# A change to a kernel

A Trainium2 kernel in raw Bass. Each change is traced through the code before it is run; then its result is given, and at the end why.

## The inputs

From the reference program:

~~~python
D_MODEL = 1024
BATCH = 1
SEQ = 512
DEPTH = 1
DEC_BATCH = 1
DEC_SEQ = 32
PAST_LEN = 256
CHUNK = 64
EPS = 1e-6
NEG = -1e30
N_HEADS_A = 16
N_KV_A = 4
GROUP_A = N_HEADS_A // N_KV_A
HEAD_DIM_A = D_MODEL // N_HEADS_A
WINDOW = 128
WIN_CHUNKS = WINDOW // CHUNK
BAND = (WIN_CHUNKS + 1) * CHUNK
N_HEADS_B = 4
DV_B = D_MODEL // N_HEADS_B
DK_B = DV_B // 2
GATE_RANK = 16
GATE_TAU = 16.0
GLA_BLOCK = 16
D_FF = (((8 * D_MODEL + 2) // 3 + 255) // 256) * 256
WA_Q = N_HEADS_A * HEAD_DIM_A
WA_KV = N_KV_A * HEAD_DIM_A
WB_K = N_HEADS_B * DK_B
WB_V = N_HEADS_B * DV_B
SPLIT_SIZES = (WA_Q, WA_KV, WA_KV, WB_K, WB_K, WB_V, WB_V, GATE_RANK, D_MODEL, D_MODEL)
SPLIT_POINTS = tuple(int(v) for v in np.cumsum(SPLIT_SIZES)[:-1])
P_IN = int(sum(SPLIT_SIZES))
kernel_name = "hybrid_swa_sink_gla_stream_step"
_drawn_inputs = setup_inputs
def setup_inputs(seed: int = 0) -> dict:
    key = jax.random.key(seed)
    ks = jax.random.split(key, 20)
    nrm = lambda k, shape, s: jax.random.normal(k, shape, jnp.float32) * s
    L = min(WINDOW, PAST_LEN)
    return {
        "x_prompt": nrm(ks[0], (BATCH, SEQ, D_MODEL), 1.0),
        "x_sample": nrm(ks[1], (DEC_BATCH, DEC_SEQ, D_MODEL), 1.0),
        "cache_swa_k": nrm(ks[2], (DEPTH, DEC_BATCH, L, N_KV_A, HEAD_DIM_A), 1.0),
        "cache_swa_v": nrm(ks[3], (DEPTH, DEC_BATCH, L, N_KV_A, HEAD_DIM_A), 1.0),
        "state_gla": nrm(ks[4], (DEPTH, DEC_BATCH, N_HEADS_B, DK_B, DV_B), 0.5),
        "w_in": nrm(ks[5], (DEPTH, D_MODEL, P_IN), D_MODEL ** -0.5),
        "w_a2": nrm(ks[6], (DEPTH, GATE_RANK, WB_K), GATE_RANK ** -0.5),
        "b_a": nrm(ks[7], (DEPTH, WB_K), 0.1),
        "g_q": 1.0 + nrm(ks[8], (DEPTH, HEAD_DIM_A), 0.02),
        "g_k": 1.0 + nrm(ks[9], (DEPTH, HEAD_DIM_A), 0.02),
        "sinks": nrm(ks[10], (DEPTH, N_HEADS_A), 0.5),
        "g_ob": 1.0 + nrm(ks[11], (DEPTH, DV_B), 0.02),
        "w_out": nrm(ks[12], (DEPTH, D_MODEL, D_MODEL), D_MODEL ** -0.5),
        "g_mix": 1.0 + nrm(ks[13], (DEPTH, D_MODEL), 0.02),
        "g_ffn": 1.0 + nrm(ks[14], (DEPTH, D_MODEL), 0.02),
        "w_gate": nrm(ks[15], (DEPTH, D_MODEL, D_FF), D_MODEL ** -0.5),
        "w_up": nrm(ks[16], (DEPTH, D_MODEL, D_FF), D_MODEL ** -0.5),
        "w_down": nrm(ks[17], (DEPTH, D_FF, D_MODEL), D_FF ** -0.5),
    }
def setup_inputs(seed=0):
    import zlib
    import numpy as np
    out = dict(_drawn_inputs(seed))
    spreads = {}
    factors = {'g_q': 40.533, 'sinks': 200.0, 'g_ob': 8.0, 'g_ffn': 4.048}
    for name, (base, spread) in spreads.items():
        noise = np.random.default_rng([zlib.crc32(name.encode()), seed]).standard_normal(out[name].shape)
        drawn = base * np.exp(spread * noise) if base else spread * noise
        out[name] = __import__('jax').numpy.asarray(drawn.astype(out[name].dtype))
    for name, factor in factors.items():
        out[name] = (out[name] * factor).astype(out[name].dtype)
    return out
~~~

## The kernel

This version passes the check below. Parts that the changes do not touch are left out, as marked.

~~~python
from contextlib import ExitStack
import numpy as np
import concourse.bass as bass
from concourse import mybir
F32 = mybir.dt.float32
F32R = mybir.dt.float32r
I32 = mybir.dt.int32
ALU = mybir.AluOpType
ACT = mybir.ActivationFunctionType
P = 128
D = 1024
SEQ = 512
DEC = 32
T = SEQ + DEC
TH = T // 2
KC = D // P
EPS = 1e-6
NEG = -1e30
HEADS_A, KV_A, HD = 16, 4, 64
CHUNK, WINDOW = 64, 128
HEADS_B, DK, DV = 4, 128, 256
RANK = 16
TAU = 16.0
FF = 2816
O_QA, O_KA, O_VA = 0, 1024, 1280
O_QB, O_KB, O_VB, O_RB = 1536, 2048, 2560, 3584
# ... lines 27 to 32 stand in the diff
SJ = NJ - 1
ROWS_ACT, ROWS_DVE = (0, 2, 4), (1, 3)
SCALE_ACT, SCALE_DVE = (0, 2), (1, 3, 4)
def input_tiles():
    tiles = [("a1", 0, [(O_A1, P)])]
    for h in range(HEADS_B):
        tiles += [("kB", h, [(O_KB + h * DK, P)]), ("qB", h, [(O_QB + h * DK, P)])]
        tiles += [("vB", 2 * h + f, [(O_VB + h * DV + f * P, P)]) for f in range(2)]
    tiles += [("kA", i, [(O_KA + i * P, P)]) for i in range(2)]
    tiles += [("vA", i, [(O_VA + i * P, P)]) for i in range(2)]
    tiles += [("qA", 4 * u + i, [(O_QA + (8 * u + i) * HD, HD), (O_QA + (8 * u + 4 + i) * HD, HD)])
              for u in range(2) for i in range(4)]
# ... lines 45 to 48 left out
IN_TILES = input_tiles()
N_IN = len(IN_TILES)
TILE_OF = {(kind, i): n for n, (kind, i, _) in enumerate(IN_TILES)}
OUT0 = N_IN
FF_GROUPS = [8, 8, 6]
GU0, DN0 = [], []
_n = OUT0 + KC
for _m in FF_GROUPS:
    GU0.append(_n)
    DN0.append(_n + 2 * _m)
    _n += 2 * _m + KC
N_TILES = _n
N_SMALL = 7
# ... lines 62 to 67 stand in the diff
NU = len(UNITS)
NB = 4
LAG_T, LAG_V = 3, 4
UNIT0 = TILE_OF["ga", 1]
EARLY = 3
KEYS_OUT = TILE_OF["qA", 2]
BIAS0 = TILE_OF["qA", 1]
def gla_tile(h, step):
    return 7 + 4 * h + (0, 1, 1, 2)[step]
def gate_tile(h):
    return 1 + h // 2
GLA_INPUTS = [4 * h + (4 if h else 3) for h in range(HEADS_B)]
GLA_FINISH = [n + (2 if h == HEADS_B - 1 else 1) for h, n in enumerate(GLA_INPUTS)]
def norm_order():
    order = []
    for n in range(N_IN + 1):
        if n >= 1 and IN_TILES[n - 1][0] in ("kA", "qA"):
            order.append(("post", n - 1))
# ... lines 86 to 89 left out
    g, j, par = UNITS[u]
    heads = (4 * g + par, 4 * g + 2 + par)
    lo = P if j == 0 else 0
    hi = P + DEC if j == SJ else 2 * P
    return g, j, par, heads, TOK[j][1], lo, hi
def mixer_program(nc, x_prompt, x_sample, cache_k, cache_v, state, w_in, w_a2, b_a, g_q, g_k, sinks,
                  g_ob, w_out, g_mix, g_ffn, w_gate, w_up, w_down,
                  y_prompt, y_sample, nk_p, nv_p, ns_p, nk_s, nv_s, ns_s):
    with ExitStack() as ctx:
        def sem(name):
            return ctx.enter_context(nc.semaphore(name))
        def tensor(where, name, shape, dt=F32):
# ... lines 102 to 110 stand in the diff
        param = tensor(ctx, "param", [P, 24])
        eps = tensor(ctx, "eps", [P, 1])
        one = tensor(ctx, "one", [P, 1])
        sinkb = tensor(ctx, "sinkb", [P, HEADS_A])
        dist = tensor(ctx, "dist", [P, 2 * P])
        sq = tensor(ctx, "sq", [P, 2, T])
        rs = tensor(ctx, "rs", [P, T])
        rt = tensor(ctx, "rt", [P, T])
        rv = tensor(ctx, "rv", [P, T])
        G_MIX, G_FFN, B_A, G_OB, G_Q, G_K = 0, 8, 16, 20, 22, 23
        mix = ExitStack()
        obT = tensor(mix, "obT", [P, KC, T])
# ... lines 123 to 128 left out
        gla = ExitStack()
# ... lines 130 to 138 left out
        CB = tensor(gla, "CB", [P, HEADS_B, NJ, P + 1])
# ... lines 140 to 155 left out
        gla.close()
        att_mem = ExitStack()
# ... lines 158 to 171 left out
        att_mem.close()
        early = ExitStack()
        e_hi = tensor(early, "e_hi", [P, EARLY, T], F32R)
        e_lo = tensor(early, "e_lo", [P, EARLY, T], F32R)
        early.close()
        rows = ExitStack()
        ffn_work = ExitStack()
# ... lines 179 to 183 left out
        rows.close()
        tensor(ffn_work, "gap_rows", [P, 2 * KC, T])
        ft = tensor(ffn_work, "ft", [P, 2, T])
        fs = tensor(ffn_work, "fs", [P, 2, T])
        fa = tensor(ffn_work, "fa", [P, 2, T])
        fg = tensor(ffn_work, "fg", [P, 2, T])
        ytok = tensor(ffn_work, "ytok", [P, 2, NJ, P])
        ffn_work.close()
        mix.close()
        f_mem = ExitStack()
        f_hi = tensor(f_mem, "f_hi", [P, KC, T], F32R)
        f_lo = tensor(f_mem, "f_lo", [P, KC, T], F32R)
        f_mem.close()
        G = [ctx.enter_context(nc.psum_tensor(f"G{s}", [P, 2 * 512], F32)) for s in range(2)]
        X = [ctx.enter_context(nc.psum_tensor(f"X{s}", [P, 2 * 512], F32)) for s in range(2)]
        XB = [X[b // 2][:, 512 * (b % 2):512 * (b % 2) + 512] for b in range(4)]
        TURNED = [X[0], X[1], G[1]]
# ... lines 201 to 204 left out
        wload = [sem(f"wload{r}") for r in range(RING)]
        w_split = sem("w_split")
        pool_step = sem("pool_step")
        gemm_done = sem("gemm_done")
        set_free = [sem("set_free0"), sem("set_free1")]
# ... lines 210 to 213 left out
        hi_done = sem("hi_done")
# ... lines 215 to 273 left out
        silu_ok = sem("silu_ok")
        fs_ok = sem("fs_ok")
        fr_ok = sem("fr_ok")
        mid_hi_ok = sem("mid_hi_ok")
# ... lines 278 to 281 left out
        block = ctx.enter_context(nc.Block())
        @block.sync
        def _(sp):
            def load_rows(js):
                for j in js:
                    t0, nt = TOK[j]
                    src = x_sample[0] if j == SJ else x_prompt[0, t0:t0 + nt, :]
                    sp.dma_start(xtok[0:nt, j, :], src).then_inc(in_x[j], 16)
            load_rows(range(NJ))
            def twice(g):
                return g.unsqueeze(1).broadcast_to([1, 2, HD])
            for dst, src in [
                    (prow[G_MIX:G_MIX + 8, :], g_mix[0].rearrange("(r n) -> r n", n=P)),
                    (prow[G_FFN:G_FFN + 8, :], g_ffn[0].rearrange("(r n) -> r n", n=P)),
                    (prow[B_A:B_A + 4, :], b_a[0].rearrange("(r n) -> r n", n=P)),
                    (prow[G_OB:G_OB + 2, :], g_ob[0].rearrange("(r n) -> r n", n=P)),
                    (prow[G_Q:G_Q + 1, :].rearrange("r (a n) -> r a n", a=2), twice(g_q)),
                    (prow[G_K:G_K + 1, :].rearrange("r (a n) -> r a n", a=2), twice(g_k)),
                    (srow[:, :], sinks)]:
                sp.dma_start(dst, src).then_inc(in_small, 16)
            for n, (_kind, _i, runs) in enumerate(IN_TILES):
                if n == 1:
# ... lines 304 to 314 stand in the diff
                    for dst, src in [(wa2[:, :], w_a2[0]),
                                     (kc_tok[:, :], cache_k[0, 0].rearrange("t h d -> t (h d)")),
                                     (vc[:, :], cache_v[0, 0].rearrange("t h d -> t (h d)")),
                                     (Sin[:, :, :], state[0, 0].rearrange("h k v -> k h v"))]:
                        sp.dma_start(dst, src).then_inc(in_caches, 16)
# ... lines 320 to 328 stand in the diff
            sp.wait_ge(pt_done, NU)
            load_rows(range(NJ))
            stream(OUT0 + RING, KC // RING - 1, lambda i, t: block_of(w_out, 0, KC, (i + 1) * (RING * P) + t * P))
            f0 = 0
            for g, m in enumerate(FF_GROUPS):
                stream(GU0[g], 2 * m // RING, lambda i, t: block_of(
                    (w_gate, w_up)[t % 2], 0, KC, i * (2 * P) + (f0 + t // 2) * P))
                stream(DN0[g], KC // RING, lambda i, t: block_of(
                    w_down, f0 * P, m, i * (RING * P) + t * P), kc=m)
                f0 += m
        @block.gpsimd
        def _(pool):
            pool.memset(ident[:, :], 0.0).then_inc(pool_step, 1)
            pool.memset(cmask[:, :], 1.0).then_inc(pool_step, 1)
            pool.wait_ge(pool_step, 2)
            pool.affine_select(out=ident[:, :], in_=ident[:, :], compare_op=ALU.not_equal, fill=1.0,
                               base=0, pattern=[[-1, P]], channel_multiplier=1).then_inc(const_pool, 1)
            pool.iota(dist[:, :], pattern=[[-1, 2 * P]], base=P, channel_multiplier=1,
                      allow_small_or_imprecise_dtypes=True).then_inc(const_pool, 1)
            pool.affine_select(out=cmask[:, :], in_=cmask[:, :], compare_op=ALU.is_ge, fill=0.0,
                               base=0, pattern=[[1, P]], channel_multiplier=-1).then_inc(pool_step, 1)
            pool.wait_ge(pool_step, 3)
# ... lines 351 to 369 stand in the diff
                for b in range(2):
                    cols = slice(b * TH, (b + 1) * TH)
# ... lines 372 to 378 stand in the diff
            pe.wait_ge(in_small, 16 * N_SMALL)
            pe.transpose(G[0][:, 0:24], prow[:, :], ident[0:24, 0:24])
            pe.matmul(G[0][:, 512:512 + HEADS_A], ones[0:1, :], srow[:, :], start=True, stop=True).then_inc(setup_pe, 1)
            def turn_input(c):
                if c % (KC // 2) == 0:
                    pe.wait_ge(x_scaled_act, len(SCALE_ACT) * (1 + c // (KC // 2)))
                    pe.wait_ge(x_scaled_dve, len(SCALE_DVE) * (1 + c // (KC // 2)))
                if c >= 3:
                    pe.wait_ge(h_ok, c - 2)
                for j, (t0, nt) in enumerate(TOK):
                    mm = pe.transpose(TURNED[c % 3][:, t0:t0 + nt], xtok[0:nt, j, c * P:(c + 1) * P],
                                      ident[0:nt, 0:nt])
                mm.then_inc(x_turned, 1)
            for c in range(3):
                turn_input(c)
            def gate_logits(h):
                pe.wait_ge(set_free[0], 1)
# ... lines 396 to 399 left out
                for b in range(2):
                    mm = pe.matmul(X[h % 2][:, 512 * b:512 * b + TH], wa2[:, h * DK:(h + 1) * DK],
                                   a1T[:, b * TH:(b + 1) * TH], start=True, stop=True)
                mm.then_inc(z_done, 1)
            def second_use(n):
                ps = G[n % 2]
                pe.wait_ge(set_free[n % 2], uses_before(n) + 1)
                if IN_TILES[n][0] in ("vB", "vA"):
                    for j, (t0, nt) in enumerate(TOK):
                        mm = pe.transpose(ps[0:nt, j * P:(j + 1) * P], raw[:, n % 2, t0:t0 + nt], ident[:, :])
                else:
                    for b in range(2):
                        mm = pe.matmul(ps[:, 512 * b:512 * b + TH], head_ones[:, :],
                                       sq[:, n % 2, b * TH:(b + 1) * TH], start=True, stop=True)
                mm.then_inc(post_done, 1)
# ... lines 415 to 431 left out
            def gla_updates(h):
                pe.wait_ge(gla_masked, h + 1)
                pe.wait_ge(gla_kot, h + 1)
                for f in range(2):
                    n = TILE_OF["vB", 2 * h + f]
                    pe.wait_ge(set_free[n % 2], uses_before(n) + 2)
# ... lines 438 to 442 left out
            def gla_outputs(h):
                pe.wait_ge(gla_state, h + 1)
                for f in range(2):
# ... lines 446 to 453 left out
                    mm = pe.matmul(XB[f][:, 0:DEC], Sin[:, h, v], qT[:, h % 2, SEQ:T], start=False, stop=True)
                mm.then_inc(gla_out, 1)
            def gla_squares(h):
                pe.wait_ge(gla_sum, h + 1)
                for b in range(2):
                    mm = pe.matmul(X[0][:, 512 * b:512 * b + TH], ones[:, :],
                                   sq[:, 0, b * TH:(b + 1) * TH], start=True, stop=True)
                mm.then_inc(gla_ssq, 1)
            def keys_out():
                pe.wait_ge(norm_done, NORMS.index(("post", TILE_OF["kA", 1])) + 1)
                pe.wait_ge(gla_norm, HEADS_B)
                for u in range(2):
                    pe.transpose(XB[0][:, u * P:(u + 1) * P], kAT[:, u, SEQ - P:SEQ], ident[:, :])
                    pe.transpose(XB[1][0:DEC, u * P:(u + 1) * P], kAT[:, u, SEQ:T], ident[:, :])
                    mm = pe.transpose(XB[2][:, u * P:(u + 1) * P], kc_tok[:, u * P:(u + 1) * P], ident[:, :])
                mm.then_inc(kt_done, 1)
            def unit_scores(u):
# ... lines 471 to 478 left out
                for a, head in enumerate(heads):
                    q = qAT[hf, 4 * (g // 2) + head % 4, t0:t0 + nq]
                    o = XB[u % 2][0:nq, a * 2 * P:(a + 1) * 2 * P]
                    if j == SJ:
                        pe.matmul(o[:, 0:P], q, kcT[hf, g // 2, :], start=True, stop=True)
                        mm = pe.matmul(o[:, P:P + DEC], q, kAT[hf, g // 2, SEQ:T], start=True, stop=True)
                    else:
                        mm = pe.matmul(o[:, lo:hi], q, kAT[hf, g // 2, t0 - P + lo:t0 - P + hi],
                                       start=True, stop=True)
                mm.then_inc(qk_done, 1)
            def unit_turn(u):
# ... lines 490 to 493 left out
                for a in range(2):
                    for kt in range(lo // P, 2):
                        nk = min(hi - kt * P, P)
                        c0 = (2 * a + kt) * P
                        mm = pe.transpose(XB[2][0:nk, c0:c0 + nq], prob[0:nq, u % NB, a, kt * P:kt * P + nk],
                                          ident[0:nq, 0:nq])
                mm.then_inc(pt_done, 1)
            def unit_values(u):
# ... lines 502 to 506 left out
                for kt in range(lo // P, 2):
# ... lines 508 to 512 left out
                    mm = pe.matmul(o, v, probT[0:nk, u % 2, :, kt, 0:nq], start=(kt == lo // P), stop=(kt == 1))
                mm.then_inc(pv_done, 1)
            beside = {}
            def put(n, k, step, *args):
                beside.setdefault((n, k), []).append((step, args))
# ... lines 518 to 538 left out
            for n in range(N_IN):
                pe.wait_ge(w_split, n + 1)
                if n >= 2:
                    pe.wait_ge(set_free[n % 2], uses_before(n))
                for kc in range(KC):
                    if n == 0:
                        if kc == 0:
                            pe.wait_ge(param_ok, 2)
                        pe.wait_ge(h_ok, kc + 1)
                    mm = chunk(n % RING, G[n % 2], kc, KC - 1, h_hi, h_lo)
                    if kc == KC - 1:
                        mm.then_inc(gemm_done, 1)
                    for step, args in beside.get((n, kc), ()):
                        step(*args)
            def turn_residual(i):
# ... lines 554 to 559 left out
                for j, (t0, nt) in enumerate(TOK):
                    mm = pe.transpose(X[0][:, t0:t0 + nt], xtok[0:nt, j, i * P:(i + 1) * P], ident[0:nt, 0:nt])
                mm.then_inc(xt_done, 1)
            for i in range(KC):
                n = OUT0 + i
                pe.wait_ge(w_split, n + 1)
                pe.wait_ge(set_free[n % 2], uses_before(n))
                for kc in range(KC):
                    if i == 0:
                        pe.wait_ge(m_lo_ok, kc + 1)
                    m_hi, m_lo = (e_hi, e_lo) if kc < EARLY else (h_hi, h_lo)
                    mm = chunk(n % RING, G[n % 2], kc, KC - 1, m_hi, m_lo)
                    if kc == KC - 1:
                        mm.then_inc(gemm_done, 1)
                    if i == 1 and kc == 2:
# ... lines 575 to 577 left out
            def turn_rows(i):
                n = DN0[-1] + i
                pe.wait_ge(set_free[n % 2], uses_before(n) + 1)
                if i >= 2:
                    pe.wait_ge(y_ok, i - 1)
                for j, (t0, nt) in enumerate(TOK):
                    mm = pe.transpose(X[i % 2][0:nt, j * P:(j + 1) * P], x2T[:, i, t0:t0 + nt], ident[:, :])
                mm.then_inc(yt_done, 1)
            for n in range(GU0[0], GU0[0] + RING):
                pe.wait_ge(w_split, n + 1)
                pe.wait_ge(set_free[n % 2], uses_before(n))
                for kc in range(KC):
                    if n == GU0[0]:
                        pe.wait_ge(f_ok, kc + 1)
                    mm = chunk(n % RING, G[n % 2], kc, KC - 1, f_hi, f_lo)
                    if kc == KC - 1:
                        mm.then_inc(gemm_done, 1)
                    if n == GU0[0] and kc == KC - 1:
                        pe.wait_ge(x2_sum, KC)
                        for b in range(2):
                            mm = pe.matmul(X[1][:, 512 * b:512 * b + TH], ones[:, :],
                                           rv[:, b * TH:(b + 1) * TH], start=True, stop=True)
                        mm.then_inc(x2_ssq, 1)
            for g, m in enumerate(FF_GROUPS):
                with pe.Fori(1 if g == 0 else 0, 2 * m // RING) as i:
                    for t in range(RING):
                        n = GU0[g] + t
                        pe.wait_ge(w_split, i * RING + (n + 1))
                        pe.wait_ge(set_free[n % 2], i * 2 + uses_before(n))
                        for kc in range(KC):
                            mm = chunk(n % RING, G[n % 2], kc, KC - 1, f_hi, f_lo)
                        mm.then_inc(gemm_done, 1)
                before = sum(FF_GROUPS[:g])
                if g < len(FF_GROUPS) - 1:
                    with pe.Fori(0, KC // RING) as i:
                        for t in range(RING):
                            n = DN0[g] + t
                            pe.wait_ge(w_split, i * RING + (n + 1))
                            pe.wait_ge(set_free[n % 2], i * 2 + uses_before(n))
                            for kc in range(m):
                                if t == 0:
                                    pe.wait_ge(mid_ok, before + kc + 1)
                                mm = chunk(n % RING, G[n % 2], kc, m - 1, h_hi, h_lo)
                            mm.then_inc(gemm_done, 1)
                else:
                    for i in range(KC):
                        n = DN0[g] + i
                        pe.wait_ge(w_split, n + 1)
                        pe.wait_ge(set_free[n % 2], uses_before(n))
                        for kc in range(m):
                            if i == 0:
                                pe.wait_ge(mid_ok, before + kc + 1)
                            mm = chunk(n % RING, G[n % 2], kc, m - 1, h_hi, h_lo)
                        mm.then_inc(gemm_done, 1)
                        if i >= 1:
                            turn_rows(i - 1)
                    turn_rows(KC - 1)
        @block.scalar
        def _(act):
            steps = [0]
            def link(ins):
# ... lines 639 to 645 stand in the diff
                    if n >= RING:
                        act.wait_ge(gemm_done, n - RING + 1)
# ... lines 648 to 654 stand in the diff
                nt = TOK[j][1]
                act.wait_ge(in_x[j], 16)
                if k >= 2:
                    act.wait_ge(x_sq, k - 1)
                act.activation((G[1], X[0])[k % 2][0:nt, :], xtok[0:nt, j, :], ACT.Square,
                               accum_out=rv[0:nt, j:j + 1]).then_inc(x_sq, 1)
            act.wait_ge(x_sq, len(ROWS_ACT))
            act.wait_ge(x_sums, len(ROWS_DVE))
            link(act.activation(rs[:, 0:NJ], rv[:, 0:NJ], ACT.Ln, scale=1.0 / D, bias=eps[:, :]))
            act.activation(rt[:, 0:NJ], rs[:, 0:NJ], ACT.Exp, scale=-0.5).then_inc(r_ok, 1)
            high_part(0)
            act.wait_ge(x_root, 1)
            for part in range(2):
                for j in SCALE_ACT:
                    x = xtok[0:TOK[j][1], j, part * D // 2:(part + 1) * D // 2]
                    act.activation(x, x, ACT.Copy, scale=rt[0:TOK[j][1], j:j + 1])\
                        .then_inc(x_scaled_act, 1)
            act.wait_ge(param_ok, 1)
            for c in range(KC):
                if c in (3, 6):
                    high_part(c // 3)
# ... lines 676 to 682 stand in the diff
                    act.wait_ge(z_ln, h)
                act.activation(h2(tB[:, 0:T]), halves(X[h % 2]), ACT.Abs,
                               bias=param[:, B_A + h:B_A + h + 1]).then_inc(z_abs, 1)
                act.wait_ge(z_abs, h + 1)
                link(act.activation(tB[:, 0:T], tB[:, 0:T], ACT.Exp, scale=-1.0))
                if h >= 1:
                    act.wait_ge(cum_ok, h)
                act.activation(tC[:, 0:T], tB[:, 0:T], ACT.Ln, bias=one[:, :]).then_inc(z_ln, 1)
            def gla_exps(h, part):
                if part == 0:
                    if h >= 2:
                        act.wait_ge(gla_state, h - 1)
                    act.wait_ge(cum_ok, HEADS_B)
                    act.activation(dec[:, h % 2, :], CB[:, h, :, P], ACT.Exp, scale=1.0 / TAU).then_inc(e_ok, 1)
                    act.wait_ge(d_ok, 5 * h + 1)
                    act.activation(tB[:, 0:T], tA[:, 0:T], ACT.Exp, scale=1.0 / TAU).then_inc(e_ok, 1)
                    act.activation(tC[:, 0:T], tA[:, 0:T], ACT.Exp, scale=-1.0 / TAU).then_inc(e_ok, 1)
                elif part == 1:
                    act.wait_ge(d_ok, 5 * h + 2)
                    act.activation(tB[:, 0:SEQ], tA[:, 0:SEQ], ACT.Exp, scale=1.0 / TAU).then_inc(e_ok, 1)
                    act.wait_ge(d_ok, 5 * h + 3)
                    act.activation(tC[:, 0:SEQ], tA[:, 0:SEQ], ACT.Exp, scale=1.0 / TAU).then_inc(e_ok, 1)
                else:
                    act.wait_ge(d_ok, 5 * h + 4)
                    act.activation(tB[:, 0:T], tA[:, 0:T], ACT.Exp, scale=1.0 / TAU).then_inc(e_ok, 1)
                    act.wait_ge(d_ok, 5 * h + 5)
                    act.activation(tC[:, :].rearrange("p (c n) -> p c n", n=P), CB[:, h, :, 1:P + 1],
                                   ACT.Exp, scale=1.0 / TAU).then_inc(e_ok, 1)
            def gla_copy_keys(h):
                act.wait_ge(gla_att, h + 1)
                link(act.activation(kot[:, 0:4, :], XB[3].rearrange("p (c n) -> p c n", c=4), ACT.Copy))
                act.activation(kot[0:DEC, SJ, :], XB[2][0:DEC, P:2 * P], ACT.Copy).then_inc(gla_kot, 1)
            def gla_copy_out(h):
                act.wait_ge(gla_out, h + 1)
                for f in range(2):
                    act.activation(obT[:, 2 * h + f, 0:SEQ], XB[2 + f], ACT.Copy)
                    ins = act.activation(obT[:, 2 * h + f, SEQ:T], XB[f][:, 0:DEC], ACT.Copy)
# ... lines 720 to 723 left out
            def root():
                link(act.activation(rs[:, :], rv[:, :], ACT.Ln))
                act.activation(rt[:, :], rs[:, :], ACT.Exp, scale=-0.5).then_inc(r_ok, 1)
            def free_raw(n):
                last = [m for m in POST_TILES if m < n and m % 2 == n % 2]
                if last and IN_TILES[last[-1]][0] in ("kA", "qA"):
                    act.wait_ge(norm_done, NORMS.index(("post", last[-1])) + 1)
                elif last:
                    act.wait_ge(post_done, POST_TILES.index(last[-1]) + 1)
            def read_out(n):
# ... lines 734 to 736 left out
                act.wait_ge(gemm_done, n + 1)
                if kind == "a1":
                    act.activation(h2(a1T[:, :]), ps[0:RANK], ACT.Copy).then_inc(set_free[s], 1)
                elif kind in ("kB", "qB"):
# ... lines 741 to 743 left out
                    act.activation(h2(dst), ps, ACT.Copy,
                                   scale=1.0 if kind == "kB" else float(DK) ** -0.5).then_inc(set_free[s], 1)
                elif kind in ("vB", "vA"):
                    free_raw(n)
                    act.activation(h2(raw[:, s, :]), ps, ACT.Copy).then_inc(set_free[s], 1)
                elif kind in ("kA", "qA"):
# ... lines 750 to 752 left out
                    act.activation(h2(raw[:, s, :]), ps, ACT.Copy).then_inc(set_free[s], 1)
                elif kind == "ga":
# ... lines 755 to 758 left out
                    act.activation(h2(gaT[:, i, :]), ps, ACT.Tanh, scale=0.5).then_inc(set_free[s], 1)
                elif kind == "rb":
                    if i >= 1:
                        act.wait_ge(set_free[s], uses_before(n))
                    act.activation(h2(th[:, 0, :]), ps, ACT.Tanh, scale=0.5).then_inc(tanh_ok, 1)
                elif kind == "gb":
                    if i >= 1:
                        act.wait_ge(gb_used, i)
                    act.activation(h2(th[:, 1, :]), ps, ACT.Tanh, scale=0.5).then_inc(set_free[s], 1)
            def keys_out():
                act.wait_ge(kt_done, 1)
                link(act.activation(kout[:, 0, :], XB[0][:, 0:2 * P], ACT.Copy))
                link(act.activation(kcT[:, :, :], XB[2][:, 0:2 * P].rearrange("p (u n) -> p u n", u=2), ACT.Copy))
                act.activation(kout[0:DEC, 1, :], XB[1][0:DEC, 0:2 * P], ACT.Copy).then_inc(kt_out, 1)
# ... lines 773 to 775 left out
                for i in range(2):
                    n = TILE_OF["vA", i]
                    act.wait_ge(set_free[n % 2], uses_before(n) + 2)
# ... lines 779 to 792 left out
            def unit_copy(u):
# ... lines 794 to 797 left out
                src = XB[2].rearrange("p (a k n) -> p a k n", a=2, k=2)
                if j < SJ and lo == 0:
                    act.activation(probT[:, u % 2, :, :, :], src, ACT.Copy).then_inc(pt_copied, 1)
                    return
                for kt in range(lo // P, 2):
                    nk = min(hi - kt * P, P)
                    ins = act.activation(probT[0:nk, u % 2, :, kt, 0:nq], src[0:nk, :, kt, 0:nq], ACT.Copy)
                ins.then_inc(pt_copied, 1)
            def slot(u):
# ... lines 807 to 810 left out
            def merged_high_part(i):
                act.wait_ge(m_ok, i + 1)
                dst = e_hi if i < EARLY else h_hi
                act.activation(dst[:, i, :], obT[:, i, :], ACT.Copy).then_inc(m_hi_ok, 1)
            for n in range(N_IN):
# ... lines 816 to 818 left out
                if n >= 1 and IN_TILES[n - 1][0] in ("kA", "qA"):
                    act.wait_ge(set_free[(n - 1) % 2], uses_before(n - 1) + 2)
                    root()
                roots = []
                for h in range(HEADS_B):
# ... lines 824 to 831 left out
                    if n == gla_tile(h, 3):
                        roots.append(h)
# ... lines 834 to 837 left out
                    act.preload_act_table_set(EXP_TANH)
                slot(2 * (n - UNIT0))
                if n == N_IN - 1:
                    act.wait_ge(m_ok, 2 * EARLY)
                    for i in range(EARLY):
                        merged_high_part(i)
                    act.wait_ge(gemm_done, N_IN)
                    for i in range(EARLY, EARLY + 2):
                        merged_high_part(i)
                read_out(n)
                if n == GLA_INPUTS[0]:
                    gla_exps(0, 1)
# ... lines 850 to 856 stand in the diff
                        states_out(h)
                        gla_copy_out(h)
                if n == KEYS_OUT:
# ... lines 860 to 866 stand in the diff
                act.wait_ge(xt_done, i + 1)
                if i >= 2:
                    act.wait_ge(set_free[n % 2], uses_before(n))
                act.activation(xTi[:, i % 2, :], X[0][:, 0:T], ACT.Copy).then_inc(xt_ok, 1)
                act.wait_ge(f_in, i + 1)
                if i >= 2:
# ... lines 873 to 900 stand in the diff
                    act.wait_ge(y_out[i % 2], 32 * (i // 2))
                link(act.activation(ytok[:, i % 2, 0:4, :], X[i % 2][:, 0:SEQ].rearrange("p (j n) -> p j n", n=P),
                                    ACT.Copy))
                act.activation(ytok[0:DEC, i % 2, SJ, :], X[i % 2][0:DEC, SEQ:SEQ + P], ACT.Copy).then_inc(y_ok, 1)
                act.wait_ge(y_ok, i + 1)
                c = slice(i * P, (i + 1) * P)
                act.dma_start(y_prompt[0, :, c].rearrange("(j p) n -> p j n", p=P), ytok[:, i % 2, 0:4, :])\
# ... lines 908 to 915 stand in the diff
            for s in range(2):
                act.wait_ge(y_out[s], 32 * KC // 2)
        @block.vector
        def _(dve):
            steps = [0]
            def link(ins):
                steps[0] += 1
                ins.then_inc(dve_step, 1)
                dve.wait_ge(dve_step, steps[0])
            def refine(x, r, t, done=None):
                link(dve.scalar_tensor_tensor(out=t, in0=x, scalar=-0.5, in1=r, op0=ALU.mult, op1=ALU.mult))
# ... lines 927 to 962 left out
            for c in range(KC):
                dve.wait_ge(h_hi_ok, c + 1)
                dve.scalar_tensor_tensor(out=h_lo[:, c, :], in0=TURNED[c % 3][:, 0:T],
                                         scalar=param[:, G_MIX + c:G_MIX + c + 1],
                                         in1=h_hi[:, c, :].bitcast(F32), op0=ALU.mult, op1=ALU.subtract)\
# ... lines 968 to 971 left out
            def gate_sums(h):
# ... lines 973 to 979 left out
                chunks = lambda t: t[:, 0:SEQ].rearrange("p (c n) -> p c n", n=P)
                link(dve.tensor_tensor(lab[:, 0:4, 1:P + 1], chunks(tA), chunks(tC), ALU.subtract))
                link(dve.tensor_tensor(lab[:, SJ, 1:DEC + 1], tA[:, SEQ:T], tC[:, SEQ:T], ALU.subtract))
# ... lines 983 to 986 left out
            def gla_inputs(h, part):
# ... lines 988 to 994 left out
                def from_boundary(w):
# ... lines 996 to 1001 left out
                    dve.tensor_tensor(d1, edge, cc[:, :, :, 0:w // 2], ALU.subtract)
                    dve.tensor_tensor(d2, cc[:, :, :, w // 2:w], edge, ALU.subtract).then_inc(d_ok, 1)
# ... lines 1004 to 1010 left out
                if part == 0:
                    for kind in ("kB", "qB"):
                        n = TILE_OF[kind, h]
                        dve.wait_ge(set_free[n % 2], uses_before(n) + 1)
# ... lines 1015 to 1018 left out
                    dve.tensor_tensor(by(32, tA[:, :].rearrange("p (c n) -> p c n", n=P), NJ), by(32, c, NJ),
                                      mid, ALU.subtract).then_inc(d_ok, 1)
# ... lines 1021 to 1030 left out
                last = CB[:, h, :, P:P + 1].broadcast_to([P, NJ, P])
                dve.tensor_tensor(tA[:, :].rearrange("p (c n) -> p c n", n=P), last, c, ALU.subtract)\
# ... lines 1033 to 1065 left out
            def mean_square(ps, scale, read):
                dve.tensor_scalar(h2(rv[:, :]), halves(ps), scale, EPS, ALU.mult, ALU.add).then_inc(*read)
# ... lines 1068 to 1082 left out
            def second_use(n):
# ... lines 1084 to 1086 left out
                if kind in ("vB", "vA"):
# ... lines 1088 to 1090 left out
                    dve.tensor_copy(dst[0:DEC, SJ, f], ps[0:DEC, SEQ:SEQ + P]).then_inc(set_free[s], 1)
                else:
                    mean_square(ps, 1.0 / HD, (set_free[s], 1))
                    dve.wait_ge(set_free[s], uses_before(n) + 2)
# ... lines 1095 to 1136 left out
            def unit_out(u):
                g, j, par, heads, nq, lo, hi = unit_shape(u)
                dve.wait_ge(pv_done, u + 1)
                for i in (2 * g, 2 * g + 1):
                    n = TILE_OF["ga", i]
                    dve.wait_ge(set_free[n % 2], uses_before(n) + 1)
                r = slice(par * HD, (par + 1) * HD)
                o = gaT[r, 2 * g:2 * g + 2, TOK[j][0]:TOK[j][0] + nq]
                src = XB[3][r, 0:2 * P].rearrange("p (a n) -> p a n", a=2)[:, :, 0:nq]
                dve.scalar_tensor_tensor(out=o, in0=o, scalar=1.0, in1=src, op0=ALU.add, op1=ALU.mult)\
                    .then_inc(oa_ok, 1)
            def slot(u):
# ... lines 1149 to 1154 left out
            def gates(n):
                kind, i, _ = IN_TILES[n]
                s = n % 2
                if kind == "rb":
                    dve.wait_ge(tanh_ok, i + 1)
                    dve.scalar_tensor_tensor(out=h2(rbu[:, :]), in0=h2(th[:, 0, :]), scalar=1.0,
                                             in1=halves(G[s]), op0=ALU.add, op1=ALU.mult)\
                        .then_inc(set_free[s], 1)
                    dve.wait_ge(set_free[s], uses_before(n) + 1)
                    link(dve.tensor_tensor(obT[:, i, :], obT[:, i, :], rbu[:, :], ALU.mult))
                elif kind == "gb":
                    dve.wait_ge(set_free[s], uses_before(n) + 1)
# ... lines 1167 to 1172 left out
            def merged_low_part(i):
                dve.wait_ge(m_hi_ok, i + 1)
                hi, lo = (e_hi, e_lo) if i < EARLY else (h_hi, h_lo)
                dve.tensor_tensor(lo[:, i, :], obT[:, i, :], hi[:, i, :].bitcast(F32), ALU.subtract)\
                    .then_inc(m_lo_ok, 1)
            merged = 0
            for n in range(N_IN):
# ... lines 1180 to 1197 left out
                slot(2 * (n - UNIT0))
                if n == N_IN - 1:
# ... lines 1200 to 1202 left out
                    dve.wait_ge(gemm_done, N_IN)
# ... lines 1204 to 1206 left out
                slot(2 * (n - UNIT0) + 1)
# ... lines 1208 to 1225 left out
            def f_low_part(c):
                dve.wait_ge(f_hi_ok, c + 1)
                dve.tensor_tensor(f_lo[:, c, :], x2g[:, c % 2, :], f_hi[:, c, :].bitcast(F32), ALU.subtract)\
# ... lines 1229 to 1231 left out
            for i in range(KC):
                n = OUT0 + i
                dve.wait_ge(gemm_done, n + 1)
                dve.wait_ge(xt_ok, i + 1)
                dve.tensor_tensor(h2(x2T[:, i, :]), halves(G[n % 2]), h2(xTi[:, i % 2, :]), ALU.add)\
                    .then_inc(set_free[n % 2], 1)
                dve.wait_ge(set_free[n % 2], uses_before(n) + 1)
# ... lines 1239 to 1255 left out
            for g, m in enumerate(FF_GROUPS):
                with dve.Fori(0, m // 2) as i:
                    for r in range(2):
                        n = GU0[g] + 2 * r
                        s, s1 = n % 2, (n + 1) % 2
                        gate = i * 2 + (before + r + 1)
                        dve.wait_ge(gemm_done, i * RING + (n + 1))
                        dve.tensor_tensor(h2(fg[:, r, :]), halves(G[s]), h2(rt[:, :]), ALU.mult)\
                            .then_inc(set_free[s], 1)
                        dve.wait_ge(set_free[s], i * 2 + (uses_before(n) + 1))
                        dve.wait_ge(silu_ok, gate)
                        dve.scalar_tensor_tensor(out=fs[:, r, :], in0=ft[:, r, :], scalar=1.0,
                                                 in1=fg[:, r, :], op0=ALU.add, op1=ALU.mult)\
# ... lines 1269 to 1274 left out
                        dve.wait_ge(gemm_done, i * RING + (n + 2))
                        dve.tensor_tensor(h2(fa[:, r, :]), h2(fs[:, r, :]), halves(G[s1]), ALU.mult)\
                            .then_inc(set_free[s1], 1)
                        dve.wait_ge(set_free[s1], i * 2 + (uses_before(n + 1) + 1))
                        dve.wait_ge(mid_hi_ok, gate)
                        at = bass.ds(i * 2 + r, 1)
                        dve.tensor_tensor(h_lo[:, at, :], fa[:, r:r + 1, :], h_hi[:, at, :].bitcast(F32),
                                          ALU.subtract).then_inc(mid_ok, 1)
                before += m
                with dve.Fori(0, KC // RING) as i:
                    for t in range(RING):
                        n = DN0[g] + t
                        dve.wait_ge(gemm_done, i * RING + (n + 1))
                        x = x2T[:, bass.ds(i * RING + t, 1), :].rearrange("p a (b n) -> p (a b) n", b=2)
                        dve.tensor_tensor(x, halves(G[n % 2]), x, ALU.add).then_inc(set_free[n % 2], 1)
# ... lines 1290 to 1293 left out
def kernel(**inputs):
# ... lines 1295 to 1298 left out
    for name in _INS:
        a = np.ascontiguousarray(inputs[name])
        arrays[f"in_{name}_dram"] = a
        args.append(nc.dram_tensor(f"in_{name}_dram", a.shape, mybir.dt.from_np(a.dtype),
                                   kind="ExternalInput").ap())
    for i, shape in enumerate(_OUTS):
        args.append(nc.dram_tensor(f"out_{i}_dram", shape, F32, kind="ExternalOutput").ap())
# ... lines 1306 to 1308 left out
~~~

## The check

Each version is built for the chip and then run in the instruction-level simulator with its race detector on. The run must end, and the outputs must be finite and agree with the reference within bounds. A version can fail by a data race, a semaphore race, a deadlock, NaN or inf, wrong values, a read of memory that it has not written, or a refusal by the build. The simulator fills memory that was never written with NaN and refuses most reads of bytes that still belong to an earlier tile.

## Change 1, to the kernel above

~~~diff
--- before.py
+++ after.py
@@ -27,6 +27,7 @@
 O_A1, O_GA, O_GB = 4608, 4624, 5648
 P_IN = 6672
 RING = 4
+AHEAD = RING - 1
 LN_EXP, EXP_TANH = "natural_log_exp_and_others", "exp_and_others"
 TOK = [(j * P, P) for j in range(SEQ // P)] + [(SEQ, DEC)]
 NJ = len(TOK)
@@ -62,6 +63,8 @@
 USES = [2 if kind in ("vB", "vA", "kA", "qA") else 1 for kind, _, _ in IN_TILES]
 USES += [1] * (N_TILES - N_IN)
 POST_TILES = [n for n in range(N_IN) if USES[n] == 2]
+def chunks_of(n):
+    return FF_GROUPS[-1] if n >= DN0[-1] else KC
 def uses_before(n):
     return sum(USES[m] for m in range(n % 2, n, 2))
 UNITS = [(g, j, par) for g in range(KV_A) for j in range(NJ) for par in range(2)]
@@ -102,9 +105,13 @@
             return where.enter_context(nc.sbuf_tensor(name, shape, dt))
         h_hi = tensor(ctx, "h_hi", [P, KC, T], F32R)
         h_lo = tensor(ctx, "h_lo", [P, KC, T], F32R)
-        wraw = tensor(ctx, "wraw", [P, RING, KC, P])
+        wraw, w_lo = [], []
+        for r in range(RING):
+            slot = ExitStack()
+            wraw.append(tensor(slot, f"wraw{r}", [P, KC, P]))
+            slot.close()
+            w_lo.append(tensor(ctx, f"w_lo{r}", [P, KC, P], F32R))
         w_hi = tensor(ctx, "w_hi", [P, RING, KC, P], F32R)
-        w_lo = tensor(ctx, "w_lo", [P, RING, KC, P], F32R)
         ident = tensor(ctx, "ident", [P, P])
         ones = tensor(ctx, "ones", [P, P])
         head_ones = tensor(ctx, "head_ones", [P, P])
@@ -304,11 +311,11 @@
                     sp.wait_ge(in_small, 16 * N_SMALL)
                     sp.wait_ge(in_x[SJ], 16)
                 if n >= RING:
-                    sp.wait_ge(w_split, n - RING + 1)
+                    sp.wait_ge(gemm_done, n - RING + 1)
                 at = 0
                 for col, width in runs:
                     src = w_in[0, :, col:col + width].rearrange("(k p) n -> p k n", p=P)
-                    sp.dma_start(wraw[:, n % RING, :, at:at + width], src).then_inc(
+                    sp.dma_start(wraw[n % RING][:, :, at:at + width], src).then_inc(
                         wload[n % RING], 32 // len(runs))
                     at += width
                 if n == RING - 1:
@@ -320,9 +327,9 @@
             def stream(n0, turns, source, kc=KC):
                 with sp.Fori(0, turns) as i:
                     for t in range(RING):
-                        sp.wait_ge(w_split, i * RING + (n0 + t - RING + 1))
+                        sp.wait_ge(gemm_done, i * RING + (n0 + t - RING + 1))
                         slot = (n0 + t) % RING
-                        sp.dma_start(wraw[:, slot, 0:kc, :], source(i, t)).then_inc(wload[slot], 32)
+                        sp.dma_start(wraw[slot][:, 0:kc, :], source(i, t)).then_inc(wload[slot], 32)
             def block_of(w, row0, kc, col):
                 return w[0, row0:row0 + kc * P, bass.ds(col, P)].rearrange("(k p) n -> p k n", p=P)
             stream(OUT0, 1, lambda i, t: block_of(w_out, 0, KC, t * P))
@@ -351,19 +358,19 @@
             cm = cmask[:, :].rearrange("p (b n) -> p b n", b=4)
             pool.affine_select(out=cm, in_=cm, compare_op=ALU.is_ge, fill=0.0, base=0,
                                pattern=[[-32, 4], [0, 32]], channel_multiplier=1).then_inc(const_pool, 1)
-            def low_part(slot):
-                pool.tensor_tensor(w_lo[:, slot, :, :], wraw[:, slot, :, :],
-                                   w_hi[:, slot, :, :].bitcast(F32), ALU.subtract).then_inc(w_split, 1)
+            def low_part(slot, kc=KC):
+                pool.tensor_tensor(w_lo[slot][:, 0:kc, :], wraw[slot][:, 0:kc, :],
+                                   w_hi[:, slot, 0:kc, :].bitcast(F32), ALU.subtract).then_inc(w_split, 1)
             for n in range(RING):
                 pool.wait_ge(hi_done, n + 1)
                 low_part(n)
-            with pool.Fori(1, N_TILES // RING) as i:
+            with pool.Fori(1, DN0[-1] // RING) as i:
                 for t in range(RING):
                     pool.wait_ge(hi_done, i * RING + (t + 1))
                     low_part(t)
-            for n in range(N_TILES // RING * RING, N_TILES):
+            for n in range(DN0[-1] // RING * RING, N_TILES):
                 pool.wait_ge(hi_done, n + 1)
-                low_part(n % RING)
+                low_part(n % RING, chunks_of(n))
         @block.tensor
         def _(pe):
             def chunk(slot, ps, kc, last, b_hi, b_lo):
@@ -372,7 +379,7 @@
                     o = ps[:, 512 * b:512 * b + TH]
                     pe.matmul(o, w_hi[:, slot, kc, :], b_hi[:, kc, cols], start=(kc == 0), stop=False)
                     pe.matmul(o, w_hi[:, slot, kc, :], b_lo[:, kc, cols], start=False, stop=False)
-                    mm = pe.matmul(o, w_lo[:, slot, kc, :], b_hi[:, kc, cols], start=False, stop=(kc == last))
+                    mm = pe.matmul(o, w_lo[slot][:, kc, :], b_hi[:, kc, cols], start=False, stop=(kc == last))
                 return mm
             pe.wait_ge(const_pool, 1)
             pe.wait_ge(const_dve, 1)
@@ -639,7 +646,7 @@
                 steps[0] += 1
                 ins.then_inc(act_step, 1)
                 act.wait_ge(act_step, steps[0])
-            def high_part(n, turn=None):
+            def high_part(n, turn=None, kc=KC):
                 slot = n % RING
                 if turn is None:
                     act.wait_ge(wload[slot], 32 * (n // RING + 1))
@@ -648,7 +655,7 @@
                 else:
                     act.wait_ge(wload[slot], turn * 32 + 32 * (n // RING + 1))
                     act.wait_ge(gemm_done, turn * RING + (n - RING + 1))
-                act.activation(w_hi[:, slot, :, :], wraw[:, slot, :, :], ACT.Copy).then_inc(hi_done, 1)
+                act.activation(w_hi[:, slot, 0:kc, :], wraw[slot][:, 0:kc, :], ACT.Copy).then_inc(hi_done, 1)
             act.preload_act_table_set(LN_EXP)
             act.wait_ge(const_dve, 3)
             for k, j in enumerate(ROWS_ACT):
@@ -676,7 +683,6 @@
                 act.wait_ge(x_turned, c + 1)
                 act.activation(h_hi[:, c, :], TURNED[c % 3][:, 0:T], ACT.Copy,
                                scale=param[:, G_MIX + c:G_MIX + c + 1]).then_inc(h_hi_ok, 1)
-            high_part(3)
             def gate_logs(h):
                 act.wait_ge(z_done, h + 1)
                 if h >= 1:
@@ -850,7 +856,7 @@
                 if n == GLA_FINISH[-1]:
                     gla_exps(HEADS_B - 1, 2)
                 if n < N_IN - 1:
-                    high_part(n + RING)
+                    high_part(n + AHEAD)
                 slot(2 * (n - UNIT0) + 1)
                 for h in range(HEADS_B):
                     if n == gla_tile(h, 2):
@@ -860,7 +866,7 @@
                     keys_out()
             for i in range(EARLY + 2, KC):
                 merged_high_part(i)
-            high_part(N_IN - 1 + RING)
+            high_part(N_IN - 1 + AHEAD)
             act.wait_ge(out_sem, 64)
             for i in range(KC):
                 n = OUT0 + i
@@ -873,28 +879,33 @@
                     act.wait_ge(x2_sum, i - 1)
                 act.activation(sq[:, i % 2, :], x2T[:, i, :], ACT.Square).then_inc(x2_sq, 1)
                 act.activation(f_hi[:, i, :], x2g[:, i % 2, :], ACT.Copy).then_inc(f_hi_ok, 1)
-                high_part(n + RING)
+                high_part(n + AHEAD)
             act.preload_act_table_set(LN_EXP)
             act.wait_ge(norm_done, len(NORMS) + 1)
             root()
             act.preload_act_table_set(EXP_TANH)
+            def gate_up_turn(n0, i, chunks=lambda n: KC):
+                for r in range(2):
+                    n = n0 + 2 * r
+                    act.wait_ge(set_free[n % 2], i * 2 + (uses_before(n) + 1))
+                    act.activation(ft[:, r, :], fg[:, r, :], ACT.Tanh, scale=0.5).then_inc(silu_ok, 1)
+                    high_part(n + AHEAD, i, chunks(n + AHEAD + RING * (FF_GROUPS[-1] // 2 - 1)))
+                    act.wait_ge(set_free[(n + 1) % 2], i * 2 + (uses_before(n + 1) + 1))
+                    act.activation(h_hi[:, bass.ds(i * 2 + r, 1), :], fa[:, r:r + 1, :], ACT.Copy)\
+                        .then_inc(mid_hi_ok, 1)
+                    high_part(n + 1 + AHEAD, i, chunks(n + 1 + AHEAD + RING * (FF_GROUPS[-1] // 2 - 1)))
             before = 0
             for g, m in enumerate(FF_GROUPS):
-                with act.Fori(0, m // 2) as i:
-                    for r in range(2):
-                        n = GU0[g] + 2 * r
-                        act.wait_ge(set_free[n % 2], i * 2 + (uses_before(n) + 1))
-                        act.activation(ft[:, r, :], fg[:, r, :], ACT.Tanh, scale=0.5).then_inc(silu_ok, 1)
-                        high_part(n + RING, i)
-                        act.wait_ge(set_free[(n + 1) % 2], i * 2 + (uses_before(n + 1) + 1))
-                        act.activation(h_hi[:, bass.ds(i * 2 + r, 1), :], fa[:, r:r + 1, :], ACT.Copy)\
-                            .then_inc(mid_hi_ok, 1)
-                        high_part(n + 1 + RING, i)
+                last = g == len(FF_GROUPS) - 1
+                with act.Fori(0, m // 2 - last) as i:
+                    gate_up_turn(GU0[g], i)
+                if last:
+                    gate_up_turn(GU0[g], m // 2 - 1, chunks_of)
                 before += m
-                if g < len(FF_GROUPS) - 1:
+                if not last:
                     with act.Fori(0, KC // RING) as i:
                         for t in range(RING):
-                            high_part(DN0[g] + t + RING, i)
+                            high_part(DN0[g] + t + AHEAD, i)
             def rows_out(i):
                 act.wait_ge(yt_done, i + 1)
                 if i >= 2:
@@ -908,8 +919,8 @@
                     .then_inc(y_out[i % 2], 16)
                 act.dma_start(y_sample[0, :, c], ytok[0:DEC, i % 2, SJ, :]).then_inc(y_out[i % 2], 16)
             for i in range(KC):
-                if DN0[-1] + RING + i < N_TILES:
-                    high_part(DN0[-1] + RING + i)
+                if DN0[-1] + AHEAD + i < N_TILES:
+                    high_part(DN0[-1] + AHEAD + i, kc=chunks_of(DN0[-1] + AHEAD + i))
                 if i >= 1:
                     rows_out(i - 1)
             rows_out(KC - 1)
~~~

### Trace

**1. The diff in order.**
- New constant `AHEAD = 3` and function `chunks_of(n)`: 6 for the last w_down tiles, else 8.
- `wraw` and `w_lo` become four tensors each. `wraw{r}` is allocated and closed, and `w_lo{r}` is then taken from the same stack top. `w_hi` now follows.
- SP waits `gemm_done` instead of `w_split` before a reload, in the input loop and in `stream`.
- Pool: `low_part` takes `kc`, its Fori ends at `DN0[-1] // RING`, and the tail is unrolled.
- PE reads `w_lo[slot][:, kc, :]`.
- ACT: `high_part` takes `kc`. `high_part(3)` before the main loop goes, and every `n + RING` becomes `n + AHEAD`.
- ACT: the gate/up body becomes `gate_up_turn`, with the last turn of group 2 peeled.

**2. Constants.** There are 53 input tiles: 1 + 16 + 2 + 2 + 8 for a1, GLA, kA, vA and qA, and 24 if the hidden lines add eight each of ga, rb and gb, as the widths in `P_IN` imply. So OUT0=53, GU0=[61,85,109], DN0=[77,101,121], N_TILES=129.

**3. Space and alias.** Both tensors of a slot are 8·128·4 = 4096 bytes per partition. Four aliased pairs save 16 KiB, and later tensors keep their relative order. From here on `wraw[r]` and `w_lo[r]` are taken as the same bytes.

**4. Can Pool overwrite raw weights that are still needed?** The readers of `wraw` are ACT's copy and Pool's own subtract. Pool runs after `pool.wait_ge(hi_done, n + 1)`, and the copy carries `.then_inc(hi_done, 1)`. The subtract has identical input and output patterns of 4-byte elements. The Trainium skill's GPSIMD reference gives each core its own 16 partitions, so no core reads another's output here. The output stays SBUF F32R, as before. Each element is read before its own result replaces it, so the values are unchanged.

**5. Can the DMA for tile n overwrite `w_lo` of n-4 while PE reads it?** SP waits `gemm_done >= n-3`. For n=4 that is 1, given by the last matmul of tile 0. For n=56 it is 53. In `stream(GU0[1], 4)` with i=3, t=3 the tile is 100 and the value 12+(85+3-3) = 97, which is tile 96 finished. At tile 128, from `stream(DN0[2], 2)` with i=1, t=3, it is 4+(121+3-3) = 125, tile 124 finished. The TensorE page says matmuls complete in program order, so the increment covers the earlier chunks. PE had waited `w_split`, hence Pool's subtract and ACT's copy of the old tile, and these are ordered before the DMA too. Every reader of the shared bytes is covered.

**6. Is `wload` still unambiguous?** The load of n+4 into a slot waits for tile n's gemm, which follows its full `wload` count. Loads of two different tiles on one `wload[r]` are never in flight together. `gemm_done` rises once per tile, from PE alone.

**7. Does ACT split each tile exactly once, in order?** Prologue: 0, then 1 at c=3 and 2 at c=6. Main loop n=0..51: 3..54. After it: 55. Output loop: 56..63. Group 0, four turns from 61: 64..79; its down Fori: 80..87. Group 1: 88..103, then 104..111. Group 2, two Fori turns: 112..119. The peeled turn has i=2. r=0 gives 112+8=120 and 113+8=121; r=1 gives 114+8=122 and 115+8=123. The final loop gives 124..128 for i=0..4. There is no gap or repeat.

**8. Chunk counts.** The argument adds `RING * (6 // 2 - 1)` = 8, equal to turn·RING. So 120 gets 8 chunks, and 121, 122 and 123 get 6. Tiles 124..128 get 6 by `kc=chunks_of(...)`. Pool's Fori covers i=1..29, tiles 4..119. Its tail covers 120 with 8 chunks and 121..128 with 6. SP loads 6 chunks for 121..128 and PE runs `range(m)` with m=6. Chunks 6 and 7 are left stale, but none of these engines touches them.

**9. Legality of the peeled turn.** `m // 2 - last` is 4, 4 and 2. With integer i=2, `bass.ds(i * 2 + r, 1)` gets 4 and 5. `block_of` already hands `bass.ds` an integer column `t * P`. The `turn` argument is 2, not None, so the counted waits are used: tile 120 waits `wload[0]` for 64+32·(112//4+1) = 992 = 32·31, which is right for the 31st load of slot 0.

**10. Does the later split plus the later load close a cycle in the input loop?** ACT iteration n issues the split of n+3. Its load needs `gemm_done >= n`, already covered by `read_out(n)`, which waited n+1. PE tile n+3 needs that split. A deadlock needs ACT to wait, before it, on a PE event at tile n+3 or later. Anything ahead of `read_out(n)` must already come by PE tile n+1, because PE tile n+2 reuses the same G and waits for tile n's release. Between read-out and split the printed lines hold only `gla_exps(0, 1)` and `gla_exps(3, 2)`, which wait `d_ok` from DVE. Some DVE waits behind `d_ok` are left out; nothing printed ties them to a tile three later.

**11. Start.** Tile 3 is now split in iteration 0, after `gemm_done >= 1`. Its load has no gemm wait. PE runs tile 0 from split 0, and the splits of 1 and 2 need only h chunks. Closed by `high_part(n + AHEAD)` at n=0.

**12. Output loop.** ACT iteration i waits `xt_done >= i+1` before the split of 53+i+3. DVE frees tile 53+i only after `dve.wait_ge(xt_ok, i + 1)`, and PE tile 53+i+2 needs that release. The residual turn therefore has to precede tile 53+i+2, and tile 53+i+3 cannot be its prerequisite. SP waits `gemm_done` 53 before load 56, then `pt_done`, then reloads `xtok`. No printed step up to tile 52 needs those rows.

**13. Feed-forward.** Split 64 comes after `silu` of pair 61. That needs tile 61 and `root()`, whose squares sum PE issues beside tile 61. Splits 62 and 63 were issued at i=6 and 7. Mid-turn, the split of n+3 precedes the wait for tile n+1, whose own split is earlier. At the end, `rows_out(i-1)` needs the turn after tile 121+i, split by then. Progress holds.

**14. Does ACT lose an ordering?** Its old gemm wait in each split was one tile stronger. In the input loop `read_out` supplies it. Before `h_hi` is rewritten, `set_free` of n+1 supplies it. In the output loop, `f_in` and `xt_done` stand in front of the writes, and `ft` is written only after tile 61 is freed. PE, SP and Pool now know more than before at each corresponding tile. No write is left uncovered in the printed lines.

**15. Weighing.** The riskiest new access is the DMA into bytes that PE reads as `w_lo`, closed by `sp.wait_ge(gemm_done, ...)` in both loops. Next is the in-place subtract, closed by `hi_done`. Counts and partial chunks agree through tile 128. What remains open is hidden schedule lines that might rely on the fourth tile of lead. The forecast is a pass.

Verdict before the run: it passes the check (chance of passing: 88 in 100).

### Result

The version passed the check.

## Why change 1 passed

A near version read memory that it had not written, or went out of bounds:

~~~text
RuntimeError: Attempt to read data for sbuf tensor wraw1 (id: 10) accessed memory that's potentially conflicting with
  - w_lo1 (line 103, 
~~~

From that version to this one:

~~~diff
--- before.py
+++ after.py
@@ -64,4 +64,6 @@
 USES += [1] * (N_TILES - N_IN)
 POST_TILES = [n for n in range(N_IN) if USES[n] == 2]
+def chunks_of(n):
+    return FF_GROUPS[-1] if n >= DN0[-1] else KC
 def uses_before(n):
     return sum(USES[m] for m in range(n % 2, n, 2))
@@ -357,17 +359,17 @@
             pool.affine_select(out=cm, in_=cm, compare_op=ALU.is_ge, fill=0.0, base=0,
                                pattern=[[-32, 4], [0, 32]], channel_multiplier=1).then_inc(const_pool, 1)
-            def low_part(slot):
-                pool.tensor_tensor(w_lo[slot][:, :, :], wraw[slot][:, :, :],
-                                   w_hi[:, slot, :, :].bitcast(F32), ALU.subtract).then_inc(w_split, 1)
+            def low_part(slot, kc=KC):
+                pool.tensor_tensor(w_lo[slot][:, 0:kc, :], wraw[slot][:, 0:kc, :],
+                                   w_hi[:, slot, 0:kc, :].bitcast(F32), ALU.subtract).then_inc(w_split, 1)
             for n in range(RING):
                 pool.wait_ge(hi_done, n + 1)
                 low_part(n)
-            with pool.Fori(1, N_TILES // RING) as i:
+            with pool.Fori(1, DN0[-1] // RING) as i:
                 for t in range(RING):
                     pool.wait_ge(hi_done, i * RING + (t + 1))
                     low_part(t)
-            for n in range(N_TILES // RING * RING, N_TILES):
+            for n in range(DN0[-1] // RING * RING, N_TILES):
                 pool.wait_ge(hi_done, n + 1)
-                low_part(n % RING)
+                low_part(n % RING, chunks_of(n))
         @block.tensor
         def _(pe):
@@ -645,5 +647,5 @@
                 ins.then_inc(act_step, 1)
                 act.wait_ge(act_step, steps[0])
-            def high_part(n, turn=None):
+            def high_part(n, turn=None, kc=KC):
                 slot = n % RING
                 if turn is None:
@@ -654,5 +656,5 @@
                     act.wait_ge(wload[slot], turn * 32 + 32 * (n // RING + 1))
                     act.wait_ge(gemm_done, turn * RING + (n - RING + 1))
-                act.activation(w_hi[:, slot, :, :], wraw[slot][:, :, :], ACT.Copy).then_inc(hi_done, 1)
+                act.activation(w_hi[:, slot, 0:kc, :], wraw[slot][:, 0:kc, :], ACT.Copy).then_inc(hi_done, 1)
             act.preload_act_table_set(LN_EXP)
             act.wait_ge(const_dve, 3)
@@ -883,18 +885,23 @@
             root()
             act.preload_act_table_set(EXP_TANH)
+            def gate_up_turn(n0, i, chunks=lambda n: KC):
+                for r in range(2):
+                    n = n0 + 2 * r
+                    act.wait_ge(set_free[n % 2], i * 2 + (uses_before(n) + 1))
+                    act.activation(ft[:, r, :], fg[:, r, :], ACT.Tanh, scale=0.5).then_inc(silu_ok, 1)
+                    high_part(n + AHEAD, i, chunks(n + AHEAD + RING * (FF_GROUPS[-1] // 2 - 1)))
+                    act.wait_ge(set_free[(n + 1) % 2], i * 2 + (uses_before(n + 1) + 1))
+                    act.activation(h_hi[:, bass.ds(i * 2 + r, 1), :], fa[:, r:r + 1, :], ACT.Copy)\
+                        .then_inc(mid_hi_ok, 1)
+                    high_part(n + 1 + AHEAD, i, chunks(n + 1 + AHEAD + RING * (FF_GROUPS[-1] // 2 - 1)))
             before = 0
             for g, m in enumerate(FF_GROUPS):
-                with act.Fori(0, m // 2) as i:
-                    for r in range(2):
-                        n = GU0[g] + 2 * r
-                        act.wait_ge(set_free[n % 2], i * 2 + (uses_before(n) + 1))
-                        act.activation(ft[:, r, :], fg[:, r, :], ACT.Tanh, scale=0.5).then_inc(silu_ok, 1)
-                        high_part(n + AHEAD, i)
-                        act.wait_ge(set_free[(n + 1) % 2], i * 2 + (uses_before(n + 1) + 1))
-                        act.activation(h_hi[:, bass.ds(i * 2 + r, 1), :], fa[:, r:r + 1, :], ACT.Copy)\
-                            .then_inc(mid_hi_ok, 1)
-                        high_part(n + 1 + AHEAD, i)
+                last = g == len(FF_GROUPS) - 1
+                with act.Fori(0, m // 2 - last) as i:
+                    gate_up_turn(GU0[g], i)
+                if last:
+                    gate_up_turn(GU0[g], m // 2 - 1, chunks_of)
                 before += m
-                if g < len(FF_GROUPS) - 1:
+                if not last:
                     with act.Fori(0, KC // RING) as i:
                         for t in range(RING):
@@ -914,5 +921,5 @@
             for i in range(KC):
                 if DN0[-1] + AHEAD + i < N_TILES:
-                    high_part(DN0[-1] + AHEAD + i)
+                    high_part(DN0[-1] + AHEAD + i, kc=chunks_of(DN0[-1] + AHEAD + i))
                 if i >= 1:
                     rows_out(i - 1)
~~~

The place most easily broken is the last eight tiles, 121 to 128. SP loads them with `sp.dma_start(wraw[slot][:, 0:kc, :], source(i, t))` and `kc=m`, which is 6, so chunks 6 and 7 of each slot are not reloaded. Since `wraw[r]` and `w_lo[r]` now share bytes, those chunks still belong to `w_lo[r]`, written by Pool for an earlier tile.

The near version read all eight chunks: `wraw[slot][:, :, :]` in both `high_part` and `low_part`. Its message names `wraw1` against `w_lo1`. Tile 121 has slot 121 % 4 = 1 and is the first six-chunk tile, so ACT's copy for it, the first reader, is likely the access refused.

Here both reads stop at `0:kc`. `chunks_of` gives 6 from tile 121 on. ACT peels the turn that splits 120 to 123, and Pool's Fori ends after tile 119, so 120 still gets 8.

The deciding rule, that the simulator refuses most reads of bytes last written as another tile, comes from the stated check and the message. Before the change `wraw` had its own memory, so its stale chunks were still its own. On a chip the near version's extra results would be unused, because PE runs `range(m)`; not run.

The trace in hindsight. Step 8 decided it: six chunks loaded, split and multiplied for tiles 121 to 128, eight for 120, with chunks 6 and 7 left stale and untouched. Step 7's sequence 0 to 128 and step 9's 992 = 32·31 recount correctly.

Step 15 ranked the DMA reload and the in-place subtract as riskiest, while the near version failed on the chunk count. The in-place subtract in step 4 rests on an element order. Steps 10 and 12 rested partly on left-out lines, and step 2 inferred 24 tiles. The pass settles, for the simulator, that the hidden schedule does not need the fourth tile of lead. The message confirms the overlap assumed in step 3.

To carry over. When a buffer is made to share bytes with another, check every reader whose extent is wider than the latest load: a stale tail that was harmless in private memory now belongs to the other tensor.
